# gMLP layer-norm affine moved from the Pool engine to the Vector engine, with a split value-load semaphore, and a new order for early loads and GLA weight cuts

A Trainium2 kernel in raw Bass, reviewed for correctness before it was run.

## The reference

~~~python
import jax, jax.numpy as jnp
from jax import lax
import numpy as np
D_MODEL = 1024
BATCH = 1
SEQ = 1024
DEPTH = 2
N_MIXERS = 4
EPS = 1e-6
D_FF = -(-8 * D_MODEL // (3 * 256)) * 256
GLA_HEADS = 4
GLA_DK = D_MODEL // (2 * GLA_HEADS)
GLA_DV = D_MODEL // GLA_HEADS
GLA_GATE_RANK = 16
GLA_TAU = 16.0
GLA_CHUNK = 64
GLA_IN = 2 * GLA_HEADS * GLA_DK + 2 * GLA_HEADS * GLA_DV + GLA_GATE_RANK
GMLP_D_FFN = 6 * D_MODEL
GMLP_HALF = GMLP_D_FFN // 2
GMLP_GROUPS = 8
GMLP_CHUNK = 128
CONV_WIDTH = 31
NSA_HEADS = 16
NSA_KV_HEADS = 4
NSA_HEAD_DIM = D_MODEL // NSA_HEADS
NSA_CMP_BLOCK = 32
NSA_CMP_STRIDE = 16
NSA_CMP_HIDDEN = 256
NSA_SEL_BLOCK = 64
NSA_TOP_N = 16
NSA_WINDOW = 512
NSA_Q_BLOCK = 128
NSA_IN = NSA_HEADS * NSA_HEAD_DIM + 6 * NSA_KV_HEADS * NSA_HEAD_DIM + 3 * NSA_HEADS
kernel_name = 'hybrid_gla_gmlp_conformer_nsa_trunk'
def n_layers_of(m):
    return len(range(m, DEPTH, N_MIXERS))
def rms_norm(x, g):
    xf = x.astype(jnp.float32)
    y = xf * lax.rsqrt(jnp.mean(xf * xf, axis=-1, keepdims=True) + EPS)
    return y.astype(x.dtype) * g
def layer_norm(x, g, b):
    xf = x.astype(jnp.float32)
    mu = jnp.mean(xf, axis=-1, keepdims=True)
    var = jnp.mean(jnp.square(xf - mu), axis=-1, keepdims=True)
    return ((xf - mu) * lax.rsqrt(var + EPS)).astype(x.dtype) * g + b
def masked_softmax(s, mask):
    s = jnp.where(mask, s.astype(jnp.float32), -1e30)
    return jnp.where(mask, jax.nn.softmax(s, axis=-1), 0.0)
def alibi_slopes(n):
    return 2.0 ** (-8.0 * jnp.arange(1, n + 1, dtype=jnp.float32) / n)
def swiglu(h, w_gate, w_up, w_down):
    return (jax.nn.silu(h @ w_gate) * (h @ w_up)) @ w_down
def gla_mixer(h, w_in, w_gate2, b_gate, g_norm, w_out):
    B, S, _ = h.shape
    H, dk, dv, C = GLA_HEADS, GLA_DK, GLA_DV, GLA_CHUNK
    proj = h @ w_in
    o1, o2, o3, o4 = H * dk, 2 * H * dk, 2 * H * dk + H * dv, 2 * H * dk + 2 * H * dv
    q = proj[..., :o1] * dk ** -0.5
    k = proj[..., o1:o2]
    v = proj[..., o2:o3]
    g_out = proj[..., o3:o4]
    a_lr = proj[..., o4:]
    log_a = jax.nn.log_sigmoid((a_lr @ w_gate2 + b_gate).astype(jnp.float32)) / GLA_TAU
    def to_chunks(t, d):
        return t.reshape(B, S // C, C, H, d).transpose(1, 0, 3, 2, 4)
    qs, ks, vs, ls = to_chunks(q, dk), to_chunks(k, dk), to_chunks(v, dv), to_chunks(log_a, dk)
    causal = jnp.tril(jnp.ones((C, C), dtype=bool))
    def step(state, inp):
        qc, kc, vc, lc = inp
        bcum = jnp.cumsum(lc, axis=2)
        o_inter = jnp.einsum('bhcd,bhde->bhce', qc * jnp.exp(bcum), state)
        diff = bcum[:, :, :, None, :] - bcum[:, :, None, :, :]
        decay = jnp.exp(jnp.where(causal[:, :, None], diff, -jnp.inf))
        attn = jnp.einsum('bhtd,bhsd,bhtsd->bhts', qc, kc, decay)
        o = o_inter + jnp.einsum('bhts,bhse->bhte', attn, vc)
        blast = bcum[:, :, -1:, :]
        k_dec = kc * jnp.exp(blast - bcum)
        state = jnp.exp(blast[:, :, 0, :])[..., None] * state + jnp.einsum('bhcd,bhce->bhde', k_dec, vc)
        return state, o
    state0 = jnp.zeros((B, H, dk, dv), jnp.float32)
    _, o = lax.scan(step, state0, (qs, ks, vs, ls))
    o = o.transpose(1, 0, 3, 2, 4).reshape(B, S, H, dv).astype(h.dtype)
    o = rms_norm(o, g_norm) * jax.nn.silu(g_out.reshape(B, S, H, dv))
    return o.reshape(B, S, H * dv) @ w_out
def gmlp_mixer(h, w_in, b_in, ln_g, ln_b, w_s, b_s, w_out):
    B, S, _ = h.shape
    G, C, E = GMLP_GROUPS, GMLP_CHUNK, GMLP_HALF
    z = jax.nn.gelu(h @ w_in + b_in)
    u, v = z[..., :E], z[..., E:]
    v = layer_norm(v, ln_g, ln_b)
    vc = v.reshape(B, S // C, C, G, E // G)
    ws = w_s * jnp.tril(jnp.ones((C, C), dtype=w_s.dtype))
    sv = jnp.einsum('gts,bnsgc->bntgc', ws, vc) + b_s.T[None, None, :, :, None]
    return (u * sv.reshape(B, S, E)) @ w_out
def conv_mixer(h, w_pw1, b_pw1, w_dw, b_dw, ln_g, ln_b, w_pw2, b_pw2):
    D = h.shape[-1]
    ag = h @ w_pw1 + b_pw1
    y = ag[..., :D] * jax.nn.sigmoid(ag[..., D:])
    y = lax.conv_general_dilated(
        y, w_dw[:, None, :], window_strides=(1,), padding=[(CONV_WIDTH - 1, 0)],
        dimension_numbers=('NWC', 'WIO', 'NWC'), feature_group_count=D) + b_dw
    y = jax.nn.silu(layer_norm(y, ln_g, ln_b))
    return y @ w_pw2 + b_pw2
def nsa_mixer(h, w_in, pe_k, w_ck1, w_ck2, pe_v, w_cv1, w_cv2, w_out):
    B, S, _ = h.shape
    H, G, dh = NSA_HEADS, NSA_KV_HEADS, NSA_HEAD_DIM
    R = H // G
    QB, W, SEL, STR = NSA_Q_BLOCK, NSA_WINDOW, NSA_SEL_BLOCK, NSA_CMP_STRIDE
    Nc = S // STR - 1
    Ns = S // SEL
    top_n = min(NSA_TOP_N, Ns)
    proj = h @ w_in
    q = (proj[..., :H * dh] * dh ** -0.5).reshape(B, S, G, R, dh).transpose(0, 2, 3, 1, 4)
    kv = proj[..., H * dh:H * dh + 6 * G * dh].reshape(B, S, 6, G, dh).transpose(2, 0, 3, 1, 4)
    gates = jax.nn.sigmoid(proj[..., H * dh + 6 * G * dh:].astype(jnp.float32))
    gates = gates.reshape(B, S, G, R, 3).transpose(0, 2, 3, 1, 4)
    def compress(t, pe, w1, w2):
        tc = t.reshape(B, G, S // STR, STR, dh)
        blocks = jnp.concatenate([tc[:, :, :-1], tc[:, :, 1:]], axis=3) + pe
        return jax.nn.gelu(blocks.reshape(B, G, Nc, NSA_CMP_BLOCK * dh) @ w1) @ w2
    k_cmp = compress(kv[0], pe_k, w_ck1, w_ck2)
    v_cmp = compress(kv[1], pe_v, w_cv1, w_cv2)
    k_sel_blocks = kv[2].reshape(B, G, Ns, SEL, dh)
    v_sel_blocks = kv[3].reshape(B, G, Ns, SEL, dh)
    k_win = jnp.pad(kv[4], ((0, 0), (0, 0), (W, 0), (0, 0)))
    v_win = jnp.pad(kv[5], ((0, 0), (0, 0), (W, 0), (0, 0)))
    sl = alibi_slopes(H).reshape(G, R)[None, :, :, None, None]
    c_start = STR * jnp.arange(Nc, dtype=jnp.int32)
    c_last = c_start + NSA_CMP_BLOCK - 1
    c_center = c_start.astype(jnp.float32) + (NSA_CMP_BLOCK - 1) / 2.0
    s_start = SEL * jnp.arange(Ns, dtype=jnp.int32)
    overlap = jnp.clip(jnp.minimum(c_start[:, None] + NSA_CMP_BLOCK, s_start[None] + SEL)
                       - jnp.maximum(c_start[:, None], s_start[None]), 0, None).astype(jnp.float32) / NSA_CMP_BLOCK
    blk = jnp.arange(Ns, dtype=jnp.int32)
    gather = jax.vmap(jax.vmap(lambda kb, ix: kb[ix]))
    def q_block(n):
        q0 = n * QB
        qb = lax.dynamic_slice_in_dim(q, q0, QB, axis=3)
        gb = lax.dynamic_slice_in_dim(gates, q0, QB, axis=3)
        t = q0 + jnp.arange(QB, dtype=jnp.int32)
        tf = t.astype(jnp.float32)
        s_c = jnp.einsum('bgrtd,bgnd->bgrtn', qb, k_cmp).astype(jnp.float32)
        s_c = s_c - sl * (tf[:, None] - c_center[None, :])
        p_c = masked_softmax(s_c, c_last[None, :] <= t[:, None])
        o_c = jnp.einsum('bgrtn,bgnd->bgrtd', p_c, v_cmp)
        imp = jnp.einsum('bgrtn,nj->bgtj', p_c, overlap)
        cur = t // SEL
        forced = (blk[None] == 0) | (blk[None] == cur[:, None]) | (blk[None] == cur[:, None] - 1)
        imp = jnp.where(forced, jnp.inf, jnp.where(blk[None] * SEL <= t[:, None], imp, -jnp.inf))
        _, idx = lax.top_k(imp, top_n)
        k_sel = gather(k_sel_blocks, idx).reshape(B, G, QB, top_n * SEL, dh)
        v_sel = gather(v_sel_blocks, idx).reshape(B, G, QB, top_n * SEL, dh)
        pos = (idx[..., None] * SEL + jnp.arange(SEL, dtype=jnp.int32)).reshape(B, G, QB, top_n * SEL)
        dist_s = t[None, None, :, None] - pos
        s_s = jnp.einsum('bgrtd,bgtkd->bgrtk', qb, k_sel).astype(jnp.float32)
        s_s = s_s - sl * dist_s[:, :, None].astype(jnp.float32)
        p_s = masked_softmax(s_s, (dist_s >= 0)[:, :, None])
        o_s = jnp.einsum('bgrtk,bgtkd->bgrtd', p_s, v_sel)
        kw = lax.dynamic_slice_in_dim(k_win, q0, W + QB, axis=2)
        vw = lax.dynamic_slice_in_dim(v_win, q0, W + QB, axis=2)
        s_pos = q0 - W + jnp.arange(W + QB, dtype=jnp.int32)
        dist_w = t[:, None] - s_pos[None]
        valid_w = (dist_w >= 0) & (dist_w < W) & (s_pos[None] >= 0)
        s_w = jnp.einsum('bgrtd,bgsd->bgrts', qb, kw).astype(jnp.float32)
        s_w = s_w - sl * dist_w.astype(jnp.float32)
        p_w = masked_softmax(s_w, valid_w)
        o_w = jnp.einsum('bgrts,bgsd->bgrtd', p_w, vw)
        return gb[..., 0:1] * o_c + gb[..., 1:2] * o_s + gb[..., 2:3] * o_w
    outs = lax.map(q_block, jnp.arange(S // QB, dtype=jnp.int32))
    o = outs.transpose(1, 0, 4, 2, 3, 5).reshape(B, S, H * dh).astype(h.dtype)
    return o @ w_out
def setup_inputs(seed: int = 0) -> dict:
    key = jax.random.key(seed)
    keys = iter(jax.random.split(key, 64))
    D = D_MODEL
    out_scale = (2.0 * DEPTH) ** -0.5
    def w(shape, fan_in, scale=1.0):
        return jax.random.normal(next(keys), shape, jnp.float32) * (scale * fan_in ** -0.5)
    def gain(shape):
        return 1.0 + 0.05 * jax.random.normal(next(keys), shape, jnp.float32)
    def bias(shape, s=0.02):
        return s * jax.random.normal(next(keys), shape, jnp.float32)
    nA, nB, nC, nD = n_layers_of(0), n_layers_of(1), n_layers_of(2), n_layers_of(3)
    dh = NSA_HEAD_DIM
    return {
        'x': jax.random.normal(next(keys), (BATCH, SEQ, D), jnp.float32),
        'norm_mix': gain((DEPTH, D)),
        'norm_ffn': gain((DEPTH, D)),
        'norm_final': gain((D,)),
        'w_ffn_gate': w((DEPTH, D, D_FF), D),
        'w_ffn_up': w((DEPTH, D, D_FF), D),
        'w_ffn_down': w((DEPTH, D_FF, D), D_FF, out_scale),
        'a_w_in': w((nA, D, GLA_IN), D),
        'a_w_gate2': w((nA, GLA_GATE_RANK, GLA_HEADS * GLA_DK), GLA_GATE_RANK),
        'a_b_gate': bias((nA, GLA_HEADS * GLA_DK), 0.5),
        'a_g_norm': gain((nA, GLA_DV)),
        'a_w_out': w((nA, GLA_HEADS * GLA_DV, D), GLA_HEADS * GLA_DV, out_scale),
        'b_w_in': w((nB, D, GMLP_D_FFN), D),
        'b_b_in': bias((nB, GMLP_D_FFN)),
        'b_ln_g': gain((nB, GMLP_HALF)),
        'b_ln_b': bias((nB, GMLP_HALF)),
        'b_w_s': w((nB, GMLP_GROUPS, GMLP_CHUNK, GMLP_CHUNK), GMLP_CHUNK, 0.5),
        'b_b_s': gain((nB, GMLP_GROUPS, GMLP_CHUNK)),
        'b_w_out': w((nB, GMLP_HALF, D), GMLP_HALF, out_scale),
        'c_w_pw1': w((nC, D, 2 * D), D),
        'c_b_pw1': bias((nC, 2 * D)),
        'c_w_dw': w((nC, CONV_WIDTH, D), CONV_WIDTH),
        'c_b_dw': bias((nC, D)),
        'c_ln_g': gain((nC, D)),
        'c_ln_b': bias((nC, D)),
        'c_w_pw2': w((nC, D, D), D, out_scale),
        'c_b_pw2': bias((nC, D)),
        'd_w_in': w((nD, D, NSA_IN), D),
        'd_pe_k': bias((nD, NSA_CMP_BLOCK, dh)),
        'd_w_ck1': w((nD, NSA_CMP_BLOCK * dh, NSA_CMP_HIDDEN), NSA_CMP_BLOCK * dh),
        'd_w_ck2': w((nD, NSA_CMP_HIDDEN, dh), NSA_CMP_HIDDEN),
        'd_pe_v': bias((nD, NSA_CMP_BLOCK, dh)),
        'd_w_cv1': w((nD, NSA_CMP_BLOCK * dh, NSA_CMP_HIDDEN), NSA_CMP_BLOCK * dh),
        'd_w_cv2': w((nD, NSA_CMP_HIDDEN, dh), NSA_CMP_HIDDEN),
        'd_w_out': w((nD, NSA_HEADS * dh, D), NSA_HEADS * dh, out_scale),
    }
def reference(x, norm_mix, norm_ffn, norm_final, w_ffn_gate, w_ffn_up, w_ffn_down,
              a_w_in, a_w_gate2, a_b_gate, a_g_norm, a_w_out,
              b_w_in, b_b_in, b_ln_g, b_ln_b, b_w_s, b_b_s, b_w_out,
              c_w_pw1, c_b_pw1, c_w_dw, c_b_dw, c_ln_g, c_ln_b, c_w_pw2, c_b_pw2,
              d_w_in, d_pe_k, d_w_ck1, d_w_ck2, d_pe_v, d_w_cv1, d_w_cv2, d_w_out):
    h = x
    for i in range(DEPTH):
        m, j = i % N_MIXERS, i // N_MIXERS
        y = rms_norm(h, norm_mix[i])
        if m == 0:
            y = gla_mixer(y, a_w_in[j], a_w_gate2[j], a_b_gate[j], a_g_norm[j], a_w_out[j])
        elif m == 1:
            y = gmlp_mixer(y, b_w_in[j], b_b_in[j], b_ln_g[j], b_ln_b[j], b_w_s[j], b_b_s[j], b_w_out[j])
        elif m == 2:
            y = conv_mixer(y, c_w_pw1[j], c_b_pw1[j], c_w_dw[j], c_b_dw[j], c_ln_g[j], c_ln_b[j],
                           c_w_pw2[j], c_b_pw2[j])
        else:
            y = nsa_mixer(y, d_w_in[j], d_pe_k[j], d_w_ck1[j], d_w_ck2[j], d_pe_v[j], d_w_cv1[j],
                          d_w_cv2[j], d_w_out[j])
        h = h + y
        h = h + swiglu(rms_norm(h, norm_ffn[i]), w_ffn_gate[i], w_ffn_up[i], w_ffn_down[i])
    return rms_norm(h, norm_final)
_drawn_inputs = setup_inputs
def setup_inputs(seed=0):
    import zlib
    import numpy as np
    out = dict(_drawn_inputs(seed))
    spreads = {}
    factors = {'a_g_norm': 3.522,
     'b_b_in': 8.0,
     'b_ln_g': 21.692,
     'b_ln_b': 54.854,
     'b_b_s': 12.541,
     'norm_ffn': 2.877}
    for name, (base, spread) in spreads.items():
        noise = np.random.default_rng([zlib.crc32(name.encode()), seed]).standard_normal(out[name].shape)
        drawn = base * np.exp(spread * noise) if base else spread * noise
        out[name] = __import__('jax').numpy.asarray(drawn.astype(out[name].dtype))
    for name, factor in factors.items():
        out[name] = (out[name] * factor).astype(out[name].dtype)
    return out
~~~

## The kernel before

This version passed the check below.

Parts that the change does not touch are left out, as marked.

~~~python
from contextlib import ExitStack
import numpy as np
import concourse.bass as bass
from concourse import mybir
F32 = mybir.dt.float32
FR = mybir.dt.float32r
U8 = mybir.dt.uint8
ALU = mybir.AluOpType
ACT = mybir.ActivationFunctionType
P = 128
EPS = 1e-6
BANK = 512
GLA_HEADS = 4
GLA_TAU = 16.0
STAGES = 4
LEVELS = [64, 32, 16, 8, 4, 2, 1]
class WeightBlocks:
    def __init__(self, phases):
        self.phase, self.slot, self.landed, self.before = {}, [], [], []
        value, last = [0] * STAGES, [0] * STAGES
        for name, iterations, dmas, slots in phases:
            self.phase[name] = (len(self.slot), len(dmas))
# ... lines 23 to 38 left out
def trunk_kernel(nc, x, norm_mix, norm_ffn, norm_final, w_ffn_gate, w_ffn_up, w_ffn_down,
# ... lines 40 to 42 left out
    _, S, D = x.shape
    F = w_ffn_gate.shape[2]
    KT = D // P
    TT = S // P
    HALVES = S // BANK
    H = GLA_HEADS
    DK, DV = D // (2 * H), D // H
    RANK = a_w_gate2.shape[1]
    o_k, o_v, o_g, o_a = H * DK, 2 * H * DK, 2 * H * DK + H * DV, 2 * H * DK + 2 * H * DV
    CH = P
    E = b_w_out.shape[1]
    G = b_w_s.shape[1]
    GC = E // G
    GE = GC // P
    FC = 256
    FT = FC // P
    FSTEPS = F // FC
# ... lines 60 to 62 left out
    qk_d = nc.dram_tensor("qk_scratch", (2 * H, P, S), F32).ap()
    v_d = nc.dram_tensor("v_scratch", (S, D), F32).ap()
    al_d = nc.dram_tensor("a_lr_scratch", (RANK, S), F32).ap()
    u_d = nc.dram_tensor("gmlp_v_scratch", (G, TT, P, GC), F32).ap()
# ... lines 67 to 73 left out
    with ExitStack() as top:
        def make(stack, name, shape, dt=F32):
            return stack.enter_context(nc.sbuf_tensor(name, shape, dt))
        def sb(name, shape, dt=F32):
            return make(top, name, shape, dt)
        def sem(name):
            return top.enter_context(nc.semaphore(name))
        ps = top.enter_context(nc.psum_tensor("ps", [P, 8, BANK], F32))
        RING = 6144
# ... lines 83 to 155 left out
        const_ld, wa_ld, wa_hi_done, wa_lo_done, consts_set = (
            sem(n) for n in ("const_ld", "wa_ld", "wa_hi_done", "wa_lo_done", "consts_set"))
        gain_ld, masks_made = sem("gain_ld"), sem("masks_made")
        x_ld = [sem(f"x_ld_{s}") for s in range(4)]
        squared, rooted, inverted, normed, turned, x_hi_done, x_lo_done = (
            [sem(f"{n}_{i}") for i in range(5)]
            for n in ("squared", "rooted", "inverted", "normed", "turned", "x_hi_done", "x_lo_done"))
        al_ready, al_copied, al_stored = sem("al_ready"), sem("al_copied"), sem("al_stored")
        proj_ready, qk_copied, v_copied = sem("proj_ready"), sem("qk_copied"), sem("v_copied")
        evac_stored = [sem(f"evac_stored_{s}") for s in range(4)]
        al_ld, xc_ld, qk_ld, v_ld, y_moved = (sem(n) for n in ("al_ld", "xc_ld", "qk_ld", "v_ld", "y_moved"))
        z_ready, g_ready, cum_ready, y_turned, level_ready, k_turned, o_ready, s_ready = (
            sem(n) for n in ("z_ready", "g_ready", "cum_ready", "y_turned", "level_ready", "k_turned",
                             "o_ready", "s_ready"))
        z_abs, z_exp, z_soft, bcum_done, exp_done, q_exp, k_exp, last_exp, g_silu, k_dec_t_done, o_sq, o_root, \
            y_hi_done = (sem(n) for n in (
                "z_abs", "z_exp", "z_soft", "bcum_done", "exp_done", "q_exp", "k_exp", "last_exp", "g_silu",
                "k_dec_t_done", "o_sq", "o_root", "y_hi_done"))
        q_scaled, log_a_done, z_done, level_kept, qk_decayed, state_done, o_inv, y_done, y_lo_done = (
            sem(n) for n in ("q_scaled", "log_a_done", "z_done", "level_kept", "qk_decayed", "state_done",
                             "o_inv", "y_done", "y_lo_done"))
        exponent_done, g_gained = sem("exponent_done"), sem("g_gained")
        xr_ld = [sem(f"xr_ld_{s}") for s in range(2)]
        ao_ready, ao_added = sem("ao_ready"), sem("ao_added")
        f_names = ("gate_ready", "up_ready", "down_ready", "silu_done", "h_hi_done", "prod_done", "h_lo_done",
                   "down_added")
        fsem = [{n: sem(f"{n}_{layer}") for n in f_names} for layer in range(2)]
        bias_ld = [sem(f"bias_ld_{s}") for s in range(2)]
        gv_ready, gv_biased, gv_gelu, gv_stat, gv_kept, mv_done, dev_done, inv_done = (
            sem(n) for n in ("gv_ready", "gv_biased", "gv_gelu", "gv_stat", "gv_kept", "mv_done", "dev_done",
                             "inv_done"))
        gv_stored = [sem(f"gv_stored_{s}") for s in range(4)]
        ws_ld, bu_ld, ln_ld, vn_ld = (sem(n) for n in ("ws_ld", "bu_ld", "ln_ld", "vn_ld"))
        ws_turned, ws_masked = sem("ws_turned"), sem("ws_masked")
        gu_ready, sv_ready, go_ready, gu_gelu, m_hi_done, sv_biased, m_done, m_lo_done, go_added = (
            sem(n) for n in ("gu_ready", "sv_ready", "go_ready", "gu_gelu", "m_hi_done", "sv_biased", "m_done",
                             "m_lo_done", "go_added"))
        vn_centred, vn_scaled, vn_done = sem("vn_centred"), sem("vn_scaled"), sem("vn_done")
        out_stored = [sem(f"out_stored_{s}") for s in range(5)]
        def wait(eng, s, value):
            if not isinstance(value, int) or value > 0:
                eng.wait_ge(s, value)
        def ring(main, more, at, n):
            return main[:, at:at + n] if at < RING else more[:, at - RING:at - RING + n]
        def w_hi(at, n):
            return ring(w_hi_main, w_hi_more, at, n)
        def w_lo(at, n):
# ... lines 203 to 240 left out
        def src(name, i, b):
# ... lines 242 to 245 left out
            if name == "gp":
                return src_gp(i, b)
            return src_ffn(int(name[-1]), i, b)
        def place(name, b):
            if name == "gla":
# ... lines 251 to 255 left out
            return at_ffn(b), BANK
        def load_block(sp, name, i, b):
            slot, _, _, before = blocks.at(name, i, b)
            wait(sp, w_lo_done, before)
            for col, n, source in src(name, i, b):
                sp.dma_start(stage[:, slot, col:col + n], source).then_inc(staged[slot], 16)
        def gla_used(m):
            if m < 4:
                return proj_ready, 8 * (m + 1)
            return (g_ready, 2 * NC - 5 + m) if m < 6 else (ao_ready, TT * (m - 5))
        def cut_hi(act, name, i, b, used):
            slot, landed, _, _ = blocks.at(name, i, b)
            at, n = place(name, b)
            wait(act, staged[slot], landed)
            if used is not None:
                wait(act, used[0], used[1])
            nc.scalar.activation(w_hi(at, n), stage[:, slot, 0:n], ACT.Copy).then_inc(w_hi_done, 1)
        def cut_lo(pool, name, i, b):
            slot, _, count, _ = blocks.at(name, i, b)
            at, n = place(name, b)
            wait(pool, w_hi_done, count)
            nc.gpsimd.tensor_tensor(w_lo(at, n), stage[:, slot, 0:n], f32(w_hi(at, n)),
                                    ALU.subtract).then_inc(w_lo_done, 1)
        def block_cut(pe, name, i, b):
            wait(pe, w_lo_done, blocks.at(name, i, b)[2])
# ... lines 281 to 290 left out
        def norm_apply(dve, n, t, source, slot):
# ... lines 292 to 295 left out
            nc.vector.scalar_tensor_tensor(out=slot, in0=source, scalar=stats[:, n, 2, t:t + 1], in1=gain_bc[:, :],
                                           op0=ALU.mult, op1=ALU.mult).then_inc(normed[n], 1)
        def turn_bank(t, b):
            return 2 * b + (0 if t in (0, 2, 4) else 1)
# ... lines 300 to 311 left out
        def norm_lo(dve, n, t):
            for b in range(2):
                dve.wait_ge(x_hi_done[n], 2 * t + b + 1)
                nc.vector.tensor_tensor(x_lo[:, 4 * b:4 * b + 4, tile(t)], k4(ps[:, turn_bank(t, b), :]),
                                        f32(x_hi[:, 4 * b:4 * b + 4, tile(t)]),
                                        ALU.subtract).then_inc(x_lo_done[n], 1)
        def x_slot(t):
            return (x_in if t % 4 < 2 else x_more)[:, t % 2, :]
        vn_flat = vn[:, :, :].rearrange("p t c -> p (t c)")
        def out_slot(t):
            s = t % 5
# ... lines 323 to 327 left out
        NL = len(LEVELS)
        NC = S // CH
        vb, vg, v_bias = vn[:, 0:2, :], vn[:, 2:6, :], vn[:, 6:8, :]
        def loop(eng, n, body):
            body(0, False)
            with eng.Fori(1, n - 1) as i:
                body(i, False)
            body(n - 1, True)
        block = top.enter_context(nc.Block())
        @block.sync
        def _(sp):
            def load_x(t):
                wait(sp, normed[0], t - 3)
                sp.dma_start(x_slot(t), x_d[t]).then_inc(x_ld[t % 4], 16)
            load_x(0)
            sp.dma_start(gain_bc[:, :], norm_mix[0].partition_broadcast(P)).then_inc(gain_ld, 16)
            load_x(1)
            sp.dma_start(ident[:, :], identity).then_inc(const_ld, 16)
            load_block(sp, "gla", 0, 0)
            load_x(2)
            load_block(sp, "gla", 0, 1)
            load_x(3)
            for b in range(2, 6):
                load_block(sp, "gla", 0, b)
            load_x(4)
            load_block(sp, "gla", 0, 6)
            load_block(sp, "gla", 0, 7)
            for t in range(5, TT):
                load_x(t)
            sp.dma_start(wa_stage[:, :, :], a_w_in[0, :, o_a:o_a + RANK].rearrange("(k p) r -> p k r", p=P)
                         ).then_inc(wa_ld, 16)
            sp.dma_start(mask_stage[:, :, :], level_masks).then_inc(const_ld, 16)
            sp.dma_start(causal[:, :], causal_matrix).then_inc(const_ld, 16)
            sp.dma_start(gnorm_bc[:, :], a_g_norm[0].partition_broadcast(P)).then_inc(const_ld, 16)
            sp.dma_start(w_gate2[0:RANK, :], a_w_gate2[0]).then_inc(const_ld, 16)
            sp.dma_start(w_gate2[RANK:RANK + 1, :], a_b_gate).then_inc(const_ld, 16)
            def chunk_loads(col, which):
                cols = bass.ds(col, CH)
                if which == "al":
                    sp.dma_start(al_c[0:RANK, :], al_d[:, cols]).then_inc(al_ld, 16)
                elif which == "xc":
                    sp.dma_start(f32(xc_hi[:, :, :]), f32(x_hi[:, :, cols])).then_inc(xc_ld, 16)
                    sp.dma_start(f32(xc_lo[:, :, :]), f32(x_lo[:, :, cols])).then_inc(xc_ld, 16)
                elif which == "qk":
                    sp.dma_start(qk[:, :, :], qk_d[:, :, cols].rearrange("h p t -> p h t")).then_inc(qk_ld, 16)
                else:
# ... lines 374 to 480 left out
            def gv(i, last):
                for par in range(2):
                    for j in range(4):
                        if par == 0:
                            load_block(sp, "gv", i, 8 + 2 * j)
                            load_block(sp, "gv", i, 8 + 2 * j + 1)
                        elif not last:
                            load_block(sp, "gv", i + 1, 2 * j)
                            load_block(sp, "gv", i + 1, 2 * j + 1)
                        else:
                            load_block(sp, "gp", 0, 2 * j)
                            load_block(sp, "gp", 0, 2 * j + 1)
                        for t in (2 * j, 2 * j + 1):
                            sp.wait_ge(gv_gelu, of(i, 16, 8 * par + t + 1))
# ... lines 495 to 504 left out
            def small_loads(g):
                sp.dma_start(ws_raw[:, :], b_w_s[0, bass.ds(g, 1)].rearrange("g t s -> t (g s)")).then_inc(ws_ld, 16)
                sp.dma_start(b_u[:, :], b_b_in[0, bass.ds(g * GC, GC)].rearrange("(e p) -> p e", p=P),
                             allow_slow_non_contiguous=True).then_inc(bu_ld, 16)
                sp.dma_start(bs_bc[:, :], b_b_s[0, bass.ds(g, 1)].rearrange("g t -> (g t)").partition_broadcast(P)
                             ).then_inc(bu_ld, 16)
            def v_loads(g):
                for t in range(TT):
                    sp.dma_start(vn[:, t, :], u_d[bass.ds(g, 1), t, :, :].rearrange("g p c -> p (g c)")
                                 ).then_inc(vn_ld, 16)
                wait(sp, vn_done, of(g, TT, 0))
                cols = bass.ds(g * GC, GC)
                sp.dma_start(ln_g_bc[:, :], b_ln_g[0, cols].partition_broadcast(P)).then_inc(ln_ld, 16)
                sp.dma_start(ln_b_bc[:, :], b_ln_b[0, cols].partition_broadcast(P)).then_inc(ln_ld, 16)
            small_loads(0)
            loop(sp, G // 2, gv)
            sp.wait_ge(normed[2], TT)
            sp.dma_start(gain_bc[:, :], norm_ffn[1].partition_broadcast(P)).then_inc(gain_ld, 16)
            for s in range(4):
# ... lines 524 to 526 left out
            def gp(g, last):
                for b in range(8, 14):
                    load_block(sp, "gp", g, b)
                if not last:
                    sp.wait_ge(sv_ready, of(g, 6, 6))
# ... lines 532 to 534 left out
                    for b in range(8):
                        load_block(sp, "gp", g + 1, b)
                else:
                    for b in range(8):
                        load_block(sp, "ffn1", 0, b)
            loop(sp, G, gp)
            sp.wait_ge(normed[3], TT)
# ... lines 542 to 546 left out
            for s in range(5):
                sp.wait_ge(out_stored[s], 16 * ((TT - 1 - s) // 5 + 1))
        @block.gpsimd
        def _(pool):
            nc.gpsimd.memset(eps_col[:, :], EPS).then_inc(consts_set, 1)
            for b in range(8):
                cut_lo(pool, "gla", 0, b)
            pool.wait_ge(wa_hi_done, 1)
            nc.gpsimd.tensor_tensor(wa_lo[:, :, :], wa_stage[:, :, :], f32(wa_hi[:, :, :]),
                                    ALU.subtract).then_inc(wa_lo_done, 1)
            for b in range(8, 40):
                cut_lo(pool, "gla", 0, b)
            def chunk(c, last):
                pool.wait_ge(bcum_done, c + 1)
                for n, b in enumerate(LEVELS):
                    bv, ev = level(bcum[:, :], b), level(ebuf[:, n % 2, :], b)
                    edge = bv[:, :, 0, b - 1:b].to_broadcast([P, H * CH // (2 * b), b])
                    wait(pool, z_done, of(c, NL, max(n - 1, 0)))
                    nc.gpsimd.tensor_tensor(ev[:, :, 1, :], bv[:, :, 1, :], edge, ALU.subtract)
                    nc.gpsimd.tensor_tensor(ev[:, :, 0, :], edge, bv[:, :, 0, :],
                                            ALU.subtract).then_inc(exponent_done, 1)
                    if 1 <= n <= 4 and isinstance(c, int) and (c == 0 or last):
                        for b8 in (2 * n - 2, 2 * n - 1):
                            cut_lo(pool, "gla", 0, (48 if last else 40) + b8)
                pool.wait_ge(g_silu, of(c, 2, 2))
                gv_ = g_sb[:, :].rearrange("p (h e) -> p h e", h=H)
                for h in range(H):
                    gain = nc.gpsimd.tensor_tensor(gv_[:, h, :], gv_[:, h, :], gnorm_bc[:, :], ALU.mult)
                gain.then_inc(g_gained, 1)
                if last:
                    for b in range(56, 64):
                        cut_lo(pool, "gla", 0, b)
            pool.wait_ge(const_ld, 16 * 6)
            loop(pool, NC, chunk)
            for b in range(8):
                cut_lo(pool, "ffn0", 0, b)
            def ffn_cuts(layer, after):
                name = f"ffn{layer}"
                def step(i, last):
                    for b in range(8, 12):
                        cut_lo(pool, name, i, b)
                    for b in range(8):
                        if not last:
                            cut_lo(pool, name, i + 1, b)
                        elif after:
                            cut_lo(pool, after, 0, b)
                loop(pool, FSTEPS, step)
            ffn_cuts(0, "gv")
            def gv(i, last):
                for b in range(8, 16):
                    cut_lo(pool, "gv", i, b)
                for b in range(8):
                    if not last:
                        cut_lo(pool, "gv", i + 1, b)
                    else:
                        cut_lo(pool, "gp", 0, b)
            loop(pool, G // 2, gv)
            def scale_vn(g):
                pool.wait_ge(ln_ld, of(g, 32, 32))
                for t in range(TT):
                    pool.wait_ge(vn_centred, of(g, TT, t + 1))
                    nc.gpsimd.tensor_tensor(vn[:, t, :], vn[:, t, :], ln_g_bc[:, :], ALU.mult
                                            ).then_inc(vn_scaled, 1)
                    pool.wait_ge(vn_scaled, of(g, TT, t + 1))
                    nc.gpsimd.tensor_tensor(vn[:, t, :], vn[:, t, :], ln_b_bc[:, :], ALU.add
                                            ).then_inc(vn_done, 1)
            scale_vn(0)
            def gp(g, last):
                for b in range(8, 14):
                    cut_lo(pool, "gp", g, b)
                for b in range(8):
                    if not last:
                        cut_lo(pool, "gp", g + 1, b)
                    else:
                        cut_lo(pool, "ffn1", 0, b)
                if not last:
                    scale_vn(g + 1)
            loop(pool, G, gp)
            ffn_cuts(1, None)
        @block.scalar
        def _(act):
            act.wait_ge(consts_set, 1)
            nc.scalar.activation(tick[:, :], eps_col[:, :], ACT.Sqrt)
            for t in range(TT):
                act.wait_ge(x_ld[t % 4], 16 * (t // 4 + 1))
                wait(act, turned[0], 2 * (t - 1))
                norm_square(act, 0, t, x_slot(t), xn0[:, t % 2, :])
                if t < 4:
                    cut_hi(act, "gla", 0, 2 * t, None)
                    cut_hi(act, "gla", 0, 2 * t + 1, None)
                if t >= 1:
                    norm_hi(act, 0, t - 1)
            norm_hi(act, 0, TT - 1)
            act.wait_ge(wa_ld, 16)
            nc.scalar.activation(wa_hi[:, :, :], wa_stage[:, :, :], ACT.Copy).then_inc(wa_hi_done, 1)
            def exp_abs(c):
                act.wait_ge(z_ready, c + 1)
                wait(act, log_a_done, of(c, 1, 0))
                nc.scalar.activation(soft[:, :], ps[:, 2, :], ACT.Abs).then_inc(z_abs, 1)
                act.wait_ge(z_abs, c + 1)
                nc.scalar.activation(soft[:, :], soft[:, :], ACT.Exp, scale=-1.0).then_inc(z_exp, 1)
            def softplus(c):
                act.wait_ge(z_exp, c + 1)
                nc.scalar.activation(soft[:, :], soft[:, :], ACT.Ln, bias=1.0).then_inc(z_soft, 1)
            for m in range(4):
                for j in range(8):
                    if j < 4:
                        cut_hi(act, "gla", 0, 8 * (m + 1) + 2 * j, gla_used(m - 1) if m else None)
                        cut_hi(act, "gla", 0, 8 * (m + 1) + 2 * j + 1, gla_used(m - 1) if m else None)
                    if m % 2 == 0:
                        q = 8 * m + j
                        act.wait_ge(proj_ready, q + 1)
                        wait(act, evac_stored[q % 4], 16 * (q // 4))
                        nc.scalar.activation(evac[:, q % 4, :], ps[:, 4 + q % 4, :], ACT.Copy).then_inc(qk_copied, 1)
                    if m == 1 and j == 0:
                        for h in range(HALVES):
                            act.wait_ge(al_ready, h + 1)
# ... lines 664 to 676 left out
                wait(act, exponent_done, of(c, NL, 0))
                wait(act, last_exp, of(c, 1, 0))
                nc.scalar.activation(bcum[:, :], ps[:, 3, :], ACT.Copy, scale=1.0 / GLA_TAU).then_inc(bcum_done, 1)
            def chunk(c, last):
                first = isinstance(c, int) and c == 0
                def expo(n):
                    act.wait_ge(exponent_done, of(c, NL, n + 1))
                    nc.scalar.activation(ebuf[:, n % 2, :], ebuf[:, n % 2, :], ACT.Exp).then_inc(exp_done, 1)
                def panel_part(n):
                    for b in (2 * n - 2, 2 * n - 1):
                        if first:
                            cut_hi(act, "gla", 0, 40 + b, gla_used(3))
                        elif last:
                            cut_hi(act, "gla", 0, 48 + b, gla_used(4))
                expo(0)
                expo(1)
                panel_part(1)
                act.wait_ge(bcum_done, c + 1)
                wait(act, o_ready, of(c, 2, 0))
                nc.scalar.activation(q_dec[:, :, :], bcum[:, :].rearrange("p (h t) -> p h t", h=H), ACT.Exp
                                     ).then_inc(q_exp, 1)
                if not last:
                    exp_abs(c + 1)
                expo(2)
                panel_part(2)
                if not first:
                    turn_hi(c - 1)
                expo(3)
                panel_part(3)
                if not last:
                    softplus(c + 1)
                expo(4)
                panel_part(4)
                if not last:
                    wait(act, k_turned, of(c, 1, 0))
                    for h in range(H):
                        nc.scalar.activation(k_dec[:, h, :], bcum[:, tile(h)], ACT.Exp, scale=-1.0,
                                             bias=bcum[:, h * CH + CH - 1:h * CH + CH]).then_inc(k_exp, 1)
                    wait(act, state_done, of(c, H, 2))
                    nc.scalar.activation(eb_last[:, :], bcum[:, CH - 1::CH], ACT.Exp).then_inc(last_exp, 1)
                expo(5)
                expo(6)
                if not last:
                    cumulated(c + 1)
                wait(act, y_turned, of(c, 2, 0))
                for b in range(2):
                    act.wait_ge(g_ready, of(c, 2, b + 1))
                    nc.scalar.activation(g_sb[:, half(b)], ps[:, b, :], ACT.Silu).then_inc(g_silu, 1)
                if not last:
                    act.wait_ge(k_turned, c + 1)
                    wait(act, s_ready, of(c, 2, 0))
                    nc.scalar.activation(k_dec_t[:, :, :], k4(ps[:, 2, :]), ACT.Copy).then_inc(k_dec_t_done, 1)
# ... lines 729 to 739 left out
            for b in range(56, 64):
                cut_hi(act, "gla", 0, b, gla_used(5))
            for t in range(TT + 2):
                if t < TT:
# ... lines 744 to 746 left out
                    if t < 4:
                        cut_hi(act, "ffn0", 0, 2 * t, gla_used(6))
                        cut_hi(act, "ffn0", 0, 2 * t + 1, gla_used(6))
                if t >= 2:
# ... lines 751 to 804 left out
            act.wait_ge(mv_done, TT)
            nc.scalar.activation(dev[:, :], mv[:, :, 1], ACT.Sqrt, bias=eps_col[:, 0:1]).then_inc(dev_done, 1)
            def gp(g, last):
                outputs_used = (go_ready, of(g, 16, 0)) if not isinstance(g, int) or g else (gv_ready, TT * G)
                act.wait_ge(bu_ld, of(g, 32, 32))
                for q in range(6):
                    hf, e = q // 3, q % 3
# ... lines 812 to 823 left out
                for t in range(TT + 2):
                    if t < TT:
                        act.wait_ge(go_added, 16 * g + 2 * t + 2)
                        wait(act, turned[3], 2 * (t - 1))
                        norm_square(act, 3, t, resid[:, t, :], work[:, t % 2, :])
# ... lines 829 to 839 left out
        def _(dve):
# ... lines 841 to 850 left out
            def log_sigmoid(c):
                dve.wait_ge(z_soft, c + 1)
                wait(dve, cum_ready, of(c, 1, 0))
                nc.vector.scalar_tensor_tensor(out=log_a[:, :], in0=ps[:, 2, :], scalar=0.0, in1=soft[:, :],
                                               op0=ALU.min, op1=ALU.subtract).then_inc(log_a_done, 1)
            def scale_q(c):
                dve.wait_ge(qk_ld, of(c, 16, 16))
                nc.vector.tensor_scalar(q_all, q_all, float(DK) ** -0.5, None, ALU.mult).then_inc(q_scaled, 1)
            for m in (1, 3):
                for j in range(8):
# ... lines 861 to 870 left out
            def turn_lo(c):
                for b in range(2):
                    dve.wait_ge(y_hi_done, of(c, 2, b + 1))
                    nc.vector.tensor_tensor(y_lo[:, 4 * b:4 * b + 4, :], k4(ps[:, 6 + b, :]),
                                            f32(y_hi[:, 4 * b:4 * b + 4, :]), ALU.subtract).then_inc(y_lo_done, 1)
            def chunk(c, last):
                first = isinstance(c, int) and c == 0
# ... lines 878 to 887 left out
                for n, b in enumerate(LEVELS):
# ... lines 889 to 895 left out
                    nc.vector.tensor_tensor(zv[:, :, 0, :], ev[:, :, 0, :], level(k_all, b)[:, :, 0, :],
                                            ALU.mult).then_inc(z_done, 1)
                    keep(n)
                    if n == 2 and not first:
# ... lines 900 to 947 left out
            norm_lo(dve, 1, TT - 1)
            def add_down(i, ready, added, n, turned_too, behind=None):
                def normalised(t):
                    return work[:, t % 2, :] if turned_too else out_slot(t)
                for t in range(TT):
                    for ch in range(2):
                        q = 2 * t + ch
                        dve.wait_ge(ready, of(i, 16, q + 1))
                        nc.vector.tensor_tensor(resid[:, t, half(ch)], resid[:, t, half(ch)], ps[:, 4 + q % 4, :],
                                                ALU.add).then_inc(added, 1)
                    if behind is not None and t >= 4:
                        behind(t)
# ... lines 960 to 969 left out
            def ffn_dve(layer, n):
                s = fsem[layer]
                def step(i, last):
                    for p in range(4):
# ... lines 974 to 977 left out
                        nc.vector.tensor_tensor(prod[:, p % 2, :], work[:, 0, half(p % 2)], ps[:, 2 + p % 2, :],
                                                ALU.mult).then_inc(s["prod_done"], 1)
                        dve.wait_ge(s["h_hi_done"], of(i, 4, p + 1))
                        nc.vector.tensor_tensor(h_lo[:, j, half(hf)], prod[:, p % 2, :],
                                                f32(h_hi[:, j, half(hf)]), ALU.subtract).then_inc(s["h_lo_done"], 1)
                    add_down(i, s["down_ready"], s["down_added"], n if last else None, n != 4)
                loop(dve, FSTEPS, step)
            ffn_dve(0, 2)
            def gv(i, last):
# ... lines 987 to 989 left out
                for par in range(2):
                    dve.wait_ge(bias_ld[par], of(i, 16, 16))
                    for t in range(TT):
                        dve.wait_ge(gv_ready, of(i, 16, 8 * par + t + 1))
                        wait(dve, gv_gelu, of(i, 16, 8 * par + t - 1))
                        nc.vector.tensor_tensor(vb[:, t % 2, :], ps[:, 4 + t % 4, 0:GC], v_bias[:, par, :], ALU.add
                                                ).then_inc(gv_biased, 1)
                        if t == 0:
# ... lines 998 to 1002 left out
                    nc.vector.tensor_scalar(st_all[:, :, bass.ds(i * 2 + par, 1), :],
                                            st6[:, :, :].rearrange("p t (g s) -> p t g s", g=1), 1.0, None, ALU.mult
                                            ).then_inc(gv_kept, 1)
            loop(dve, G // 2, gv)
            dve.wait_ge(gv_kept, G)
            for t in range(TT):
                nc.vector.bn_aggr(mv[:, t, :], st_all[:, t, :, :].rearrange("p g s -> p (g s)")).then_inc(mv_done, 1)
            dve.wait_ge(dev_done, 1)
            nc.vector.reciprocal(dev[:, :], dev[:, :]).then_inc(inv_done, 1)
            dve.wait_ge(inv_done, 1)
            def centre(g, t0, n):
                if t0 == 0:
                    dve.wait_ge(vn_ld, of(g, 16 * TT, 16 * TT))
                for t in range(t0, t0 + n):
                    nc.vector.tensor_scalar(vn[:, t, :], vn[:, t, :], mv[:, t, 0:1], dev[:, t:t + 1], ALU.subtract,
                                            ALU.mult).then_inc(vn_centred, 1)
            def mask_spatial(g):
                dve.wait_ge(ws_turned, g + 1)
                wait(dve, sv_ready, of(g, 6, 0))
                nc.vector.tensor_tensor(ws_t[:, :], ps[:, 1, 0:P], causal[:, :], ALU.mult).then_inc(ws_masked, 1)
            mask_spatial(0)
            centre(0, 0, TT)
            def gp(g, last):
                if not isinstance(g, int) or g:
                    mask_spatial(g)
                dve.wait_ge(bu_ld, of(g, 32, 32))
                for q in range(6):
                    hf, e = q // 3, q % 3
                    t1 = work[:, 1, half(q % 2)]
                    dve.wait_ge(sv_ready, of(g, 6, q + 1))
                    wait(dve, m_hi_done, of(g, 6, q - 1))
                    nc.vector.tensor_tensor(k4(t1), k4(ps[:, 2 + q % 2, :]),
                                            bs_bc[:, :].rearrange("p (o t) -> p o t", o=1).to_broadcast([P, 4, P]),
                                            ALU.add).then_inc(sv_biased, 1)
                    dve.wait_ge(sv_biased, of(g, 6, q + 1))
                    dve.wait_ge(gu_gelu, of(g, 6, q + 1))
                    nc.vector.tensor_tensor(t1, t1, work[:, 0, half(q % 2)], ALU.mult).then_inc(m_done, 1)
                    dve.wait_ge(m_hi_done, of(g, 6, q + 1))
                    nc.vector.tensor_tensor(m_lo[:, e, half(hf)], t1, f32(m_hi[:, e, half(hf)]), ALU.subtract
                                            ).then_inc(m_lo_done, 1)
                def centre_two(t):
                    centre(g + 1, 2 * (t - 4), 2)
                add_down(g, go_ready, go_added, 3 if last else None, True, None if last else centre_two)
            loop(dve, G, gp)
            ffn_dve(1, 4)
        @block.tensor
        def _(pe):
            pe.wait_ge(const_ld, 16)
            for t in range(TT // 2):
                norm_turn(pe, 0, t, xn0[:, t % 2, :])
            pe.wait_ge(x_lo_done[0], TT)
            def gate_logits(c):
                pe.wait_ge(al_ld, of(c, 16, 16))
                if not isinstance(c, int) or c > 0:
                    pe.wait_ge(state_done, of(c, H, 2 - H))
                pe.matmul(ps[:, 2, :], al_c[:, :], w_gate2[:, :], start=True, stop=True).then_inc(z_ready, 1)
            def cumulate(c):
                pe.wait_ge(log_a_done, c + 1)
                for h in range(H):
                    mm = pe.matmul(ps[:, 3, tile(h)], log_a[:, tile(h)], causal[:, :], start=True, stop=True)
                mm.then_inc(cum_ready, 1)
            for m in range(4):
# ... lines 1065 to 1257 left out
            def gp(g, last):
                pe.wait_ge(ws_ld, of(g, 16, 16))
                wait(pe, gu_gelu, of(g, 6, 0))
                pe.transpose(ps[:, 1, 0:P], ws_raw[:, :], ident[:, :]).then_inc(ws_turned, 1)
                lag = 2 if isinstance(g, int) and g == 0 else 1
                def spatial(q):
                    hf, e = q // 3, q % 3
                    if q == 0:
                        pe.wait_ge(ws_masked, g + 1)
                    pe.wait_ge(vn_done, of(g, TT, 4 * hf + 4))
                    wait(pe, sv_biased, of(g, 6, q - 1))
                    for c in range(4):
# ... lines 1270 to 1288 left out
                for t in range(TT):
                    if t % 4 == 0:
                        pe.wait_ge(m_lo_done, of(g, 6, 3 + 3 * (t // 4)))
                    for ch in range(2):
                        q = 2 * t + ch
                        wait(pe, go_added, of(g, 16, q - 3))
                        for k in range(GE):
                            if t == 0:
                                block_cut(pe, "gp", g, 8 + 2 * k + ch)
                            at = at_gp(8 + 2 * k + ch)
                            mm = product(pe, ps[:, 4 + q % 4, :], m_hi[:, k, tile(t)], m_lo[:, k, tile(t)],
                                         w_hi(at, BANK), w_lo(at, BANK), k, k == GE - 1)
                        mm.then_inc(go_ready, 1)
                    if last and t >= 2:
                        norm_turn(pe, 3, t - 2, work[:, (t - 2) % 2, :])
            loop(pe, G, gp)
            ffn_pe(1, 3, 4)
_INS = ["x", "norm_mix", "norm_ffn", "norm_final", "w_ffn_gate", "w_ffn_up", "w_ffn_down",
# ... lines 1307 to 1314 left out
def kernel(**inputs):
# ... lines 1316 to 1321 left out
    for name, a in given.items():
        arrays[f"in_{name}"] = a
        args.append(nc.dram_tensor(f"in_{name}", a.shape, mybir.dt.from_np(a.dtype), kind="ExternalInput").ap())
    shape = given["x"].shape
    args.append(nc.dram_tensor("out_0", shape, F32, kind="ExternalOutput").ap())
# ... lines 1327 to 1330 left out
~~~

## The change

The layer norm of the gMLP value half becomes two fused Vector passes, `(v - mean) * g` and then `* inv_std + b`, so the Pool engine only cuts weights and the `vn_scaled` handshake goes away. The value loads signal two semaphores, one for each half of the token tiles, so normalising can start when the first four tiles and the affine rows have landed. At kernel start the third token tile is loaded before the first weight blocks, and ScalarE cuts weights after it has evacuated the transposes. In the last GLA chunk the eight output-projection blocks are spread over levels 1 to 6 through a shared helper, `behind_level`.

~~~diff
--- before.py
+++ after.py
@@ -184,14 +184,15 @@
         gv_ready, gv_biased, gv_gelu, gv_stat, gv_kept, mv_done, dev_done, inv_done = (
             sem(n) for n in ("gv_ready", "gv_biased", "gv_gelu", "gv_stat", "gv_kept", "mv_done", "dev_done",
                              "inv_done"))
         gv_stored = [sem(f"gv_stored_{s}") for s in range(4)]
-        ws_ld, bu_ld, ln_ld, vn_ld = (sem(n) for n in ("ws_ld", "bu_ld", "ln_ld", "vn_ld"))
+        ws_ld, bu_ld, ln_ld = (sem(n) for n in ("ws_ld", "bu_ld", "ln_ld"))
+        vn_ld = [sem(f"vn_ld_{s}") for s in range(2)]
         ws_turned, ws_masked = sem("ws_turned"), sem("ws_masked")
         gu_ready, sv_ready, go_ready, gu_gelu, m_hi_done, sv_biased, m_done, m_lo_done, go_added = (
             sem(n) for n in ("gu_ready", "sv_ready", "go_ready", "gu_gelu", "m_hi_done", "sv_biased", "m_done",
                              "m_lo_done", "go_added"))
-        vn_centred, vn_scaled, vn_done = sem("vn_centred"), sem("vn_scaled"), sem("vn_done")
+        vn_centred, vn_done = sem("vn_centred"), sem("vn_done")
         out_stored = [sem(f"out_stored_{s}") for s in range(5)]
         def wait(eng, s, value):
             if not isinstance(value, int) or value > 0:
                 eng.wait_ge(s, value)
@@ -262,8 +263,14 @@
         def gla_used(m):
             if m < 4:
                 return proj_ready, 8 * (m + 1)
             return (g_ready, 2 * NC - 5 + m) if m < 6 else (ao_ready, TT * (m - 5))
+        def behind_level(first, last, n):
+            if first and 1 <= n <= 4:
+                return [40 + 2 * n - 2, 40 + 2 * n - 1]
+            if last:
+                return {1: [48], 2: [49], 3: [50], 4: [51], 5: [52], 6: [53, 54, 55]}.get(n, [])
+            return []
         def cut_hi(act, name, i, b, used):
             slot, landed, _, _ = blocks.at(name, i, b)
             at, n = place(name, b)
             wait(act, staged[slot], landed)
@@ -342,17 +349,17 @@
             load_x(0)
             sp.dma_start(gain_bc[:, :], norm_mix[0].partition_broadcast(P)).then_inc(gain_ld, 16)
             load_x(1)
             sp.dma_start(ident[:, :], identity).then_inc(const_ld, 16)
+            load_x(2)
             load_block(sp, "gla", 0, 0)
-            load_x(2)
             load_block(sp, "gla", 0, 1)
             load_x(3)
-            for b in range(2, 6):
+            for b in range(2, 5):
                 load_block(sp, "gla", 0, b)
             load_x(4)
-            load_block(sp, "gla", 0, 6)
-            load_block(sp, "gla", 0, 7)
+            for b in range(5, 8):
+                load_block(sp, "gla", 0, b)
             for t in range(5, TT):
                 load_x(t)
             sp.dma_start(wa_stage[:, :, :], a_w_in[0, :, o_a:o_a + RANK].rearrange("(k p) r -> p k r", p=P)
                          ).then_inc(wa_ld, 16)
@@ -510,9 +517,9 @@
                              ).then_inc(bu_ld, 16)
             def v_loads(g):
                 for t in range(TT):
                     sp.dma_start(vn[:, t, :], u_d[bass.ds(g, 1), t, :, :].rearrange("g p c -> p (g c)")
-                                 ).then_inc(vn_ld, 16)
+                                 ).then_inc(vn_ld[t // 4], 16)
                 wait(sp, vn_done, of(g, TT, 0))
                 cols = bass.ds(g * GC, GC)
                 sp.dma_start(ln_g_bc[:, :], b_ln_g[0, cols].partition_broadcast(P)).then_inc(ln_ld, 16)
                 sp.dma_start(ln_b_bc[:, :], b_ln_b[0, cols].partition_broadcast(P)).then_inc(ln_ld, 16)
@@ -564,11 +571,10 @@
                     wait(pool, z_done, of(c, NL, max(n - 1, 0)))
                     nc.gpsimd.tensor_tensor(ev[:, :, 1, :], bv[:, :, 1, :], edge, ALU.subtract)
                     nc.gpsimd.tensor_tensor(ev[:, :, 0, :], edge, bv[:, :, 0, :],
                                             ALU.subtract).then_inc(exponent_done, 1)
-                    if 1 <= n <= 4 and isinstance(c, int) and (c == 0 or last):
-                        for b8 in (2 * n - 2, 2 * n - 1):
-                            cut_lo(pool, "gla", 0, (48 if last else 40) + b8)
+                    for b8 in behind_level(isinstance(c, int) and c == 0, last, n):
+                        cut_lo(pool, "gla", 0, b8)
                 pool.wait_ge(g_silu, of(c, 2, 2))
                 gv_ = g_sb[:, :].rearrange("p (h e) -> p h e", h=H)
                 for h in range(H):
                     gain = nc.gpsimd.tensor_tensor(gv_[:, h, :], gv_[:, h, :], gnorm_bc[:, :], ALU.mult)
@@ -600,28 +606,16 @@
                         cut_lo(pool, "gv", i + 1, b)
                     else:
                         cut_lo(pool, "gp", 0, b)
             loop(pool, G // 2, gv)
-            def scale_vn(g):
-                pool.wait_ge(ln_ld, of(g, 32, 32))
-                for t in range(TT):
-                    pool.wait_ge(vn_centred, of(g, TT, t + 1))
-                    nc.gpsimd.tensor_tensor(vn[:, t, :], vn[:, t, :], ln_g_bc[:, :], ALU.mult
-                                            ).then_inc(vn_scaled, 1)
-                    pool.wait_ge(vn_scaled, of(g, TT, t + 1))
-                    nc.gpsimd.tensor_tensor(vn[:, t, :], vn[:, t, :], ln_b_bc[:, :], ALU.add
-                                            ).then_inc(vn_done, 1)
-            scale_vn(0)
             def gp(g, last):
                 for b in range(8, 14):
                     cut_lo(pool, "gp", g, b)
                 for b in range(8):
                     if not last:
                         cut_lo(pool, "gp", g + 1, b)
                     else:
                         cut_lo(pool, "ffn1", 0, b)
-                if not last:
-                    scale_vn(g + 1)
             loop(pool, G, gp)
             ffn_cuts(1, None)
         @block.scalar
         def _(act):
@@ -630,13 +624,13 @@
             for t in range(TT):
                 act.wait_ge(x_ld[t % 4], 16 * (t // 4 + 1))
                 wait(act, turned[0], 2 * (t - 1))
                 norm_square(act, 0, t, x_slot(t), xn0[:, t % 2, :])
-                if t < 4:
-                    cut_hi(act, "gla", 0, 2 * t, None)
-                    cut_hi(act, "gla", 0, 2 * t + 1, None)
                 if t >= 1:
                     norm_hi(act, 0, t - 1)
+                if 1 <= t <= 4:
+                    cut_hi(act, "gla", 0, 2 * t - 2, None)
+                    cut_hi(act, "gla", 0, 2 * t - 1, None)
             norm_hi(act, 0, TT - 1)
             act.wait_ge(wa_ld, 16)
             nc.scalar.activation(wa_hi[:, :, :], wa_stage[:, :, :], ACT.Copy).then_inc(wa_hi_done, 1)
             def exp_abs(c):
@@ -682,13 +676,10 @@
                 def expo(n):
                     act.wait_ge(exponent_done, of(c, NL, n + 1))
                     nc.scalar.activation(ebuf[:, n % 2, :], ebuf[:, n % 2, :], ACT.Exp).then_inc(exp_done, 1)
                 def panel_part(n):
-                    for b in (2 * n - 2, 2 * n - 1):
-                        if first:
-                            cut_hi(act, "gla", 0, 40 + b, gla_used(3))
-                        elif last:
-                            cut_hi(act, "gla", 0, 48 + b, gla_used(4))
+                    for b in behind_level(first, last, n):
+                        cut_hi(act, "gla", 0, b, gla_used(3 if first else 4))
                 expo(0)
                 expo(1)
                 panel_part(1)
                 act.wait_ge(bcum_done, c + 1)
@@ -714,9 +705,11 @@
                                              bias=bcum[:, h * CH + CH - 1:h * CH + CH]).then_inc(k_exp, 1)
                     wait(act, state_done, of(c, H, 2))
                     nc.scalar.activation(eb_last[:, :], bcum[:, CH - 1::CH], ACT.Exp).then_inc(last_exp, 1)
                 expo(5)
+                panel_part(5)
                 expo(6)
+                panel_part(6)
                 if not last:
                     cumulated(c + 1)
                 wait(act, y_turned, of(c, 2, 0))
                 for b in range(2):
@@ -1009,20 +1002,27 @@
                 nc.vector.bn_aggr(mv[:, t, :], st_all[:, t, :, :].rearrange("p g s -> p (g s)")).then_inc(mv_done, 1)
             dve.wait_ge(dev_done, 1)
             nc.vector.reciprocal(dev[:, :], dev[:, :]).then_inc(inv_done, 1)
             dve.wait_ge(inv_done, 1)
-            def centre(g, t0, n):
-                if t0 == 0:
-                    dve.wait_ge(vn_ld, of(g, 16 * TT, 16 * TT))
+            def layer_norm(g, t0, n):
+                dve.wait_ge(ln_ld, of(g, 32, 32))
+                dve.wait_ge(vn_ld[t0 // 4], of(g, 64, 64))
                 for t in range(t0, t0 + n):
-                    nc.vector.tensor_scalar(vn[:, t, :], vn[:, t, :], mv[:, t, 0:1], dev[:, t:t + 1], ALU.subtract,
-                                            ALU.mult).then_inc(vn_centred, 1)
+                    nc.vector.scalar_tensor_tensor(out=vn[:, t, :], in0=vn[:, t, :], scalar=mv[:, t, 0:1],
+                                                   in1=ln_g_bc[:, :], op0=ALU.subtract, op1=ALU.mult
+                                                   ).then_inc(vn_centred, 1)
+                for t in range(t0, t0 + n):
+                    dve.wait_ge(vn_centred, of(g, TT, t + 1))
+                    nc.vector.scalar_tensor_tensor(out=vn[:, t, :], in0=vn[:, t, :], scalar=dev[:, t:t + 1],
+                                                   in1=ln_b_bc[:, :], op0=ALU.mult, op1=ALU.add
+                                                   ).then_inc(vn_done, 1)
             def mask_spatial(g):
                 dve.wait_ge(ws_turned, g + 1)
                 wait(dve, sv_ready, of(g, 6, 0))
                 nc.vector.tensor_tensor(ws_t[:, :], ps[:, 1, 0:P], causal[:, :], ALU.mult).then_inc(ws_masked, 1)
             mask_spatial(0)
-            centre(0, 0, TT)
+            layer_norm(0, 0, 4)
+            layer_norm(0, 4, 4)
             def gp(g, last):
                 if not isinstance(g, int) or g:
                     mask_spatial(g)
                 dve.wait_ge(bu_ld, of(g, 32, 32))
@@ -1039,11 +1039,11 @@
                     nc.vector.tensor_tensor(t1, t1, work[:, 0, half(q % 2)], ALU.mult).then_inc(m_done, 1)
                     dve.wait_ge(m_hi_done, of(g, 6, q + 1))
                     nc.vector.tensor_tensor(m_lo[:, e, half(hf)], t1, f32(m_hi[:, e, half(hf)]), ALU.subtract
                                             ).then_inc(m_lo_done, 1)
-                def centre_two(t):
-                    centre(g + 1, 2 * (t - 4), 2)
-                add_down(g, go_ready, go_added, 3 if last else None, True, None if last else centre_two)
+                def norm_two(t):
+                    layer_norm(g + 1, 2 * (t - 4), 2)
+                add_down(g, go_ready, go_added, 3 if last else None, True, None if last else norm_two)
             loop(dve, G, gp)
             ffn_dve(1, 4)
         @block.tensor
         def _(pe):
~~~

## The check

The check is the build for the chip, then a run in the instruction-level simulator with its race detector on. The run must end, and the outputs must be finite and agree with the reference within bounds. The ways it can end:

A. it passes
B. a data race: two accesses to the same memory (SBUF, PSUM or DRAM) that nothing orders, a PSUM bank conflict among them
C. a semaphore race: a wait that different increments can meet, or an increment or clear that is not ordered with a wait and can change what the wait sees
D. deadlock or hang: instructions wait on each other for ever, whether the build finds the cycle, the simulator stops, or the run times out
E. NaN or inf turns up in an output or on the way
F. wrong values: finite, but they differ from the reference by more than the check allows
G. a read of memory that was never written or still holds another tile's data, or an access out of bounds
H. the build refuses the kernel: no space, an operand or instruction that the hardware rules do not allow, or a check of the builder such as low-precision accumulation
I. the chip stops the program with an error

## The review, before the run

**`vn` across groups.** SP's DMA writes it, DVE rewrites it twice in place, and PE reads it in `spatial`.
- The DMA for group g+1 follows `sp.wait_ge(sv_ready, of(g, 6, 6))`. PE reaches that count only after `pe.wait_ge(vn_done, of(g, TT, 4 * hf + 4))` with hf = 1. The refill is therefore ordered behind both DVE passes and the PE reads.
- Pass two reads what pass one wrote on the same engine. It waits `vn_centred` at 8g+t+1, and pass one has issued those increments in the same call, so DVE cannot block itself.
- PE's wait for 8g+4 still means tiles 0 to 3, because DVE increments `vn_done` in tile order.

**`vn_ld`.** Each semaphore receives 4 × 16 = 64 per group, and the wait is 64g+64, the full total. Further increments are held behind `sv_ready`. The deferred calls use t0 = 0, 2, 4, 6, so `t0 // 4` gives 0, 0, 1, 1, which matches `vn_ld[t // 4]`.

**`ln_g_bc`, `ln_b_bc`.** The reload waits `vn_done` ≥ 8g. Pass two waited on pass one, so this covers the reads of both tensors. `ln_ld` gains 32 per group and DVE waits for 32g+32. The next increments cannot start before that group is normalised.

**Deadlock in gMLP.**
- In `add_down(g)` at t = 4, DVE now also waits for the affine loads of g+1. SP needs `sv_ready` 6g+6 and `vn_done` 8(g+1), both reached before DVE enters `add_down(g)`.
- For group 0 the `vn_done` wait is zero and is skipped.
- Pool loses waits and gains none. Its remaining cuts are ordered by `w_hi_done`, and the ScalarE instruction behind that count carries the reuse wait.

**Start-up order.** There are four staging slots, so block 4 needs `w_lo_done` ≥ 1 and block 7 needs ≥ 4.
- ScalarE cuts blocks 0 and 1 at t = 1. By then it needs only x tiles 0 and 1, the gain and the identity, all issued before block 4.
- Blocks 2 and 3 are cut at t = 2, using `load_x(2)` and blocks loaded without waiting.
- `load_x(4)` sits behind block 4, and ScalarE first needs it at t = 4, after the cuts that free block 4's slot.
- Blocks 5 to 7 need cuts 1 to 3, finished by t = 2. `load_x(5)` behind them is not needed before t = 5.
- Cuts 6 and 7 come before `norm_hi(4)`. PE may therefore place its first projection, which needs all eight blocks, before the fifth tile's transpose.

**Last GLA chunk (least trusted).**
- ScalarE and Pool both follow `behind_level`: 48, 49, 50, 51, 52, then 53 to 55, then 56 to 63. The order agrees with the counts.
- Pool emits level n's exponents before it waits for that level's cut. ScalarE runs `expo(n)` before `panel_part(n)`, including the new calls for 5 and 6.
- Loads 53 to 55 need cuts 49 to 51, made at levels 2 to 4. Load 52 needs cut 48.
- The wait for `g_ready` ≥ 15 already stood at level 1, so PE produces it without later levels.
- SP's own last-chunk order is not shown. A cycle could come from a SP action placed after these loads that levels 3 to 6 require. In the last chunk no next-chunk inputs remain to load, so this looks unlikely.

**Operands and numerics.** `scalar_tensor_tensor` with a `[P, 1]` pointer scalar is the form `norm_apply` uses. All operands cover 128 partitions × 384 columns. The VectorE page of the Trainium skill warns about two SBUF inputs that start in different quadrants; these all start at partition 0. Multiplying by gain before the inverse deviation changes only rounding.

**Statistics.** `mv` and `dev` are read after `inv_done`, which follows `dev_done` and so `mv_done`.

**Resources.** One semaphore is added and one removed. No PSUM bank changes owner.

A 83%, B 4%, C 2%, D 5%, E 1%, F 2%, G 1%, H 1%, I 1%.

Forecast: A.

## The result

The version passed the check.

## Why

The run passed, so the shown order and counts held over the whole simulated program with its race detector on. The reasons below are read from the code. The slips are not run.

**In-place passes on `vn`.** DVE now does both passes. Pass one ends in `.then_inc(vn_centred, 1)`. Pass two on tile t waits `dve.wait_ge(vn_centred, of(g, TT, t + 1))`, a count that earlier instructions of the same call or earlier calls already supply. Without that wait, a Vector instruction would read what an earlier one wrote with no semaphore between. The VectorE page of the Trainium skill says the pipeline flush does not make a same-engine read-after-write safe. The stale reads it measured were between two consecutive instructions; here at least one other pass sits between the write and the read of a tile.

**`vn` handed to PE and back to SP.** DVE raises `vn_done` once per tile in tile order, so PE's `pe.wait_ge(vn_done, of(g, TT, 4 * hf + 4))` still means four or eight finished tiles. SP waits `sp.wait_ge(sv_ready, of(g, 6, 6))` in `gp`. The sixth product of a group belongs to hf = 1, and PE has by then waited for all eight tiles. The call that refills `vn` after this wait is left out above.

**Split load semaphore.** Tiles 0 to 3 raise `vn_ld[0]` by 4 × 16 = 64 per group, and tiles 4 to 7 raise `vn_ld[1]` by the same. `dve.wait_ge(vn_ld[t0 // 4], of(g, 64, 64))` asks for the full total. The deferred calls pass t0 = 0, 2, 4, 6, so no call straddles the halves. Keeping the old target of 128 per group on a split semaphore would have starved DVE.

**Affine rows.** `ln_g_bc` is read by pass one and `ln_b_bc` by pass two. SP reloads both after `wait(sp, vn_done, of(g, TT, 0))`. Since pass two waits for pass one, that count covers both readers. DVE waits for 32 increments per group on `ln_ld`, the two DMAs' full total. Had `ln_ld` been dropped when Pool's `scale_vn` was removed, nothing would have ordered the load before the reads.

**Start-up.** With `STAGES = 4` used in rotation, block 4 reuses block 0's slot. SP places block 4 before `load_x(4)`. ScalarE's trip t = 4 first waits for tile 4. Cut 0 now sits at t = 1, ahead of that wait, and needs only inputs issued before block 4. Had cut 0 been placed after the trip-4 wait, SP would wait at block 4 for `w_lo_done`, and ScalarE would wait for the tile behind it.

**Last GLA chunk.** Both engines take the list from `behind_level`, so cuts run 48, 49, 50, 51, 52, then 53 to 55. In code order, Pool emits level n's `exponent_done` and then waits in `cut_lo`. ScalarE runs `expo(n)` and then `panel_part(n)`. Each awaited item lies ahead of the other engine's wait. If Pool cut first, it would wait for a cut that ScalarE places after `expo(n)`, while ScalarE would wait there for Pool's exponents.

**Not settled.** Most of the body of `WeightBlocks`, SP's order in the last chunk, and PE's first projections are left out above. Slot rotation and the placement of those loads are inferred from the visible lines and the pass. Nothing printed gives a timing, so whether the change is faster is open.

## On a chip

One fault to look for on a chip is a hang that the VectorE page of the Trainium skill describes: an instruction whose two SBUF inputs start in different quadrants can hang together with a later Vector instruction. The new `scalar_tensor_tensor` calls take full-partition slices, so none of them is such an instruction. The SBUF page says a Vector instruction with two SBUF inputs contends with a GpSimd instruction that reads SBUF, and the one that starts second waits for the other to finish, so the new passes can delay Pool's weight cuts or be delayed by them; no chip run is shown.

## The review in hindsight

The review was right. The deciding step was to follow each buffer's old ordering after Pool's role went away: "Pass two waited on pass one, so this covers the reads of both tensors" closes the affine reload, and "Each semaphore receives 4 × 16 = 64 per group, and the wait is 64g+64" closes the split. It also checked that deferred calls with t0 = 2 and 6 pick the right half.

For the moved cuts it paired each wait with its producer's place in the other engine's program, and it named the last GLA chunk as least trusted because SP's order there is not shown. That reservation was fair.

One real weakness is that some statements are firmer than the printed code. "The DMA for group g+1 follows `sp.wait_ge(sv_ready, of(g, 6, 6))`" rests on a call inside left-out lines. The slot counts for blocks 4 and 7 assume a rotation whose table is also left out. Both are plausible and the pass agrees with them, but they were inferences and should have been marked as such.

## What to carry to other kernels

When work moves from one engine to another, list every semaphore the old engine waited on and check that the new engine waits on the same facts, including the wait that protects a reload. When a load semaphore is split, recount the increments per piece and check that every caller's index picks the piece it reads. When two engines interleave extra steps into a shared loop, drive both from one list and check that each raises what the other awaits before its own wait. In-place passes on the Vector engine still need a semaphore wait or an explicit drain between the write of a tile and the next read of it.
